# Passing the hidden-step semaphore of the expert window as an argument on the vector engine, with several long lines rewrapped

A Trainium2 kernel in raw Bass, reviewed for correctness before it was run.

## The reference

~~~python
import math
import jax, jax.numpy as jnp
from jax import lax
import numpy as np
D_MODEL = 1024
BATCH = 1
SEQ = 512
DEPTH = 2
MEM_LEN = 256
HEAD_DIM = 64
DA_HEADS = 4
DA_V_DIM = 2 * HEAD_DIM
GQ_HEADS = 8
GQ_KV_HEADS = 2
GQ_REP = GQ_HEADS // GQ_KV_HEADS
MX_HEADS = 4
MX_HEAD_DIM = 128
BRANCH_W = 512
N_BRANCHES = 3
GRID_W = 64
ROPE_THETA = 10000.0
Q_BLOCK = 128
NORM_EPS = 1e-6
N_GROUPS = 4
EXPERTS_PER_GROUP = 8
N_EXPERTS = N_GROUPS * EXPERTS_PER_GROUP
TOP_K = 2
D_EXPERT = 512
MOE_BLOCK = 128
IN_WIDTHS = (DA_HEADS * 2 * HEAD_DIM,
             DA_HEADS * 2 * HEAD_DIM,
             DA_HEADS * DA_V_DIM,
             GQ_HEADS * HEAD_DIM,
             GQ_KV_HEADS * HEAD_DIM,
             GQ_KV_HEADS * HEAD_DIM,
             MX_HEADS * MX_HEAD_DIM,
             N_BRANCHES * D_MODEL)
D_IN = sum(IN_WIDTHS)
kernel_name = 'hybrid_diffattn_axialgqa_memxattn_hiermoe'
F32 = jnp.float32
def rms_norm(x, g):
    xf = x.astype(F32)
    y = xf * lax.rsqrt(jnp.mean(xf * xf, axis=-1, keepdims=True) + NORM_EPS)
    return (y * g.astype(F32)).astype(x.dtype)
def rope_angles_1d(S):
    pos = jnp.arange(S, dtype=F32)
    inv = ROPE_THETA ** (-jnp.arange(0, HEAD_DIM, 2, dtype=F32) / HEAD_DIM)
    return pos[:, None] * inv[None, :]
def rope_angles_axial(S):
    rows = S // GRID_W
    row = jnp.broadcast_to(jnp.arange(rows, dtype=F32)[:, None], (rows, GRID_W)).reshape(-1)
    col = jnp.broadcast_to(jnp.arange(GRID_W, dtype=F32)[None, :], (rows, GRID_W)).reshape(-1)
    axis_dim = HEAD_DIM // 2
    inv = ROPE_THETA ** (-jnp.arange(0, axis_dim, 2, dtype=F32) / axis_dim)
    return jnp.concatenate([row[:, None] * inv, col[:, None] * inv], axis=-1)
def apply_rope(x, ang):
    S, half = ang.shape
    shape = (S,) + (1,) * (x.ndim - 3) + (half,)
    c = jnp.cos(ang).reshape(shape)
    s = jnp.sin(ang).reshape(shape)
    xf = x.astype(F32)
    x1, x2 = xf[..., :half], xf[..., half:]
    return jnp.concatenate([x1 * c - x2 * s, x2 * c + x1 * s], axis=-1).astype(x.dtype)
def to_blocks(t):
    B, S = t.shape[:2]
    return t.reshape((B, S // Q_BLOCK, Q_BLOCK) + t.shape[2:]).swapaxes(0, 1)
def from_blocks(t):
    nb, B, qb = t.shape[:3]
    return t.swapaxes(0, 1).reshape((B, nb * qb) + t.shape[3:])
def diff_attention(q, k, v, lam):
    scale = HEAD_DIM ** -0.5
    def one_block(qb):
        s = jnp.einsum('bqhcd,bkhcd->bhcqk', qb, k).astype(F32) * scale
        p = jax.nn.softmax(s, axis=-1)
        a = p[:, :, 0] - lam * p[:, :, 1]
        return jnp.einsum('bhqk,bkhe->bqhe', a.astype(v.dtype), v)
    return from_blocks(lax.map(one_block, to_blocks(q)))
def gqa_attention(q, k, v):
    scale = HEAD_DIM ** -0.5
    def one_block(qb):
        s = jnp.einsum('bqnrd,bsnd->bnrqs', qb, k).astype(F32) * scale
        p = jax.nn.softmax(s, axis=-1)
        return jnp.einsum('bnrqs,bsnd->bqnrd', p.astype(v.dtype), v)
    return from_blocks(lax.map(one_block, to_blocks(q)))
def memory_attention(q, k, v):
    s = jnp.einsum('bqhe,bmhe->bhqm', q, k).astype(F32) * (MX_HEAD_DIM ** -0.5)
    p = jax.nn.softmax(s, axis=-1)
    return jnp.einsum('bhqm,bmhe->bqhe', p.astype(v.dtype), v)
def hier_route(t, w_rg, b_rg, w_re, b_re):
    g_prob = jax.nn.softmax((t @ w_rg + b_rg).astype(F32), axis=-1)
    g_idx = jnp.argmax(g_prob, axis=-1)
    g_p = jnp.max(g_prob, axis=-1)
    e_logits = (t @ w_re + b_re).astype(F32).reshape(-1, N_GROUPS, EXPERTS_PER_GROUP)
    in_group = jnp.take_along_axis(e_logits, g_idx[:, None, None], axis=1)[:, 0]
    e_prob = jax.nn.softmax(in_group, axis=-1)
    top_p, top_i = lax.top_k(e_prob, TOP_K)
    top_p = top_p / jnp.sum(top_p, axis=-1, keepdims=True)
    weights = g_p[:, None] * top_p
    experts = (g_idx[:, None] * EXPERTS_PER_GROUP + top_i).astype(jnp.int32)
    return experts, weights
def moe_forward(t, experts, weights, w_gate, w_up, w_down):
    T, D = t.shape
    A = T * TOP_K
    P = A + N_EXPERTS * MOE_BLOCK
    NB = P // MOE_BLOCK
    flat_e = experts.reshape(-1)
    flat_tok = jnp.arange(A, dtype=jnp.int32) // TOP_K
    flat_w = weights.reshape(-1)
    order = jnp.argsort(flat_e)
    se, stok, sw = flat_e[order], flat_tok[order], flat_w[order]
    counts = jnp.bincount(flat_e, length=N_EXPERTS)
    starts = jnp.cumsum(counts) - counts
    padded = (counts + MOE_BLOCK - 1) // MOE_BLOCK * MOE_BLOCK
    pends = jnp.cumsum(padded)
    pstarts = pends - padded
    dest = pstarts[se] + (jnp.arange(A, dtype=jnp.int32) - starts[se])
    buf = jnp.zeros((P, D), t.dtype).at[dest].set(t[stok])
    block_start = jnp.arange(NB, dtype=jnp.int32) * MOE_BLOCK
    block_e = jnp.minimum(jnp.searchsorted(pends, block_start, side='right'), N_EXPERTS - 1)
    def run(args):
        xb, e = args
        hid = jax.nn.silu(xb @ w_gate[e]) * (xb @ w_up[e])
        return hid @ w_down[e]
    ybuf = lax.map(run, (buf.reshape(NB, MOE_BLOCK, D), block_e)).reshape(P, D)
    y = ybuf[dest] * sw[:, None].astype(t.dtype)
    return jax.ops.segment_sum(y, stok, num_segments=T)
def setup_inputs(seed: int = 0) -> dict:
    key = jax.random.key(seed)
    ks = jax.random.split(key, 32)
    def nrm(k, shape, scale):
        return jax.random.normal(k, shape, F32) * scale
    def gain(k, shape):
        return 1.0 + 0.02 * jax.random.normal(k, shape, F32)
    D = D_MODEL
    return {
        'x': nrm(ks[0], (BATCH, SEQ, D), 1.0),
        'mem': nrm(ks[1], (BATCH, MEM_LEN, D), 1.0),
        'mem_norm_g': gain(ks[2], (D,)),
        'w_mem_kv': nrm(ks[3], (D, 2 * MX_HEADS * MX_HEAD_DIM), D ** -0.5),
        'norm1_g': gain(ks[4], (DEPTH, D)),
        'w_in': nrm(ks[5], (DEPTH, D, D_IN), D ** -0.5),
        'lam_q1': nrm(ks[6], (DEPTH, HEAD_DIM), 0.1),
        'lam_k1': nrm(ks[7], (DEPTH, HEAD_DIM), 0.1),
        'lam_q2': nrm(ks[8], (DEPTH, HEAD_DIM), 0.1),
        'lam_k2': nrm(ks[9], (DEPTH, HEAD_DIM), 0.1),
        'subln_g': gain(ks[10], (DEPTH, DA_V_DIM)),
        'q_norm_g': gain(ks[11], (DEPTH, HEAD_DIM)),
        'k_norm_g': gain(ks[12], (DEPTH, HEAD_DIM)),
        'w_up_a': nrm(ks[13], (DEPTH, BRANCH_W, D), BRANCH_W ** -0.5),
        'w_up_b': nrm(ks[14], (DEPTH, BRANCH_W, D), BRANCH_W ** -0.5),
        'w_up_c': nrm(ks[15], (DEPTH, BRANCH_W, D), BRANCH_W ** -0.5),
        'w_out': nrm(ks[16], (DEPTH, D, D), D ** -0.5),
        'norm2_g': gain(ks[17], (DEPTH, D)),
        'w_router_group': nrm(ks[18], (DEPTH, D, N_GROUPS), D ** -0.5),
        'b_router_group': nrm(ks[19], (DEPTH, N_GROUPS), 0.01),
        'w_router_expert': nrm(ks[20], (DEPTH, D, N_EXPERTS), D ** -0.5),
        'b_router_expert': nrm(ks[21], (DEPTH, N_EXPERTS), 0.01),
        'w_exp_gate': nrm(ks[22], (DEPTH, N_EXPERTS, D, D_EXPERT), D ** -0.5),
        'w_exp_up': nrm(ks[23], (DEPTH, N_EXPERTS, D, D_EXPERT), D ** -0.5),
        'w_exp_down': nrm(ks[24], (DEPTH, N_EXPERTS, D_EXPERT, D), D_EXPERT ** -0.5),
        'final_norm_g': gain(ks[25], (D,)),
    }
def reference(x, mem, mem_norm_g, w_mem_kv, norm1_g, w_in, lam_q1, lam_k1, lam_q2, lam_k2,
              subln_g, q_norm_g, k_norm_g, w_up_a, w_up_b, w_up_c, w_out, norm2_g,
              w_router_group, b_router_group, w_router_expert, b_router_expert,
              w_exp_gate, w_exp_up, w_exp_down, final_norm_g):
    B, S, D = x.shape
    ang_1d = rope_angles_1d(S)
    ang_2d = rope_angles_axial(S)
    split_idx = [int(i) for i in np.cumsum(IN_WIDTHS)[:-1]]
    mem_kv = rms_norm(mem, mem_norm_g) @ w_mem_kv
    mk, mv = jnp.split(mem_kv, 2, axis=-1)
    M = mem.shape[1]
    mk = mk.reshape(B, M, MX_HEADS, MX_HEAD_DIM)
    mv = mv.reshape(B, M, MX_HEADS, MX_HEAD_DIM)
    for l in range(DEPTH):
        h = rms_norm(x, norm1_g[l])
        proj = h @ w_in[l]
        aq, ak, av, bq, bk, bv, cq, gl = jnp.split(proj, split_idx, axis=-1)
        lam_init = 0.8 - 0.6 * math.exp(-0.3 * l)
        lam = (jnp.exp(jnp.sum(lam_q1[l].astype(F32) * lam_k1[l].astype(F32)))
               - jnp.exp(jnp.sum(lam_q2[l].astype(F32) * lam_k2[l].astype(F32))) + lam_init)
        aq = apply_rope(aq.reshape(B, S, DA_HEADS, 2, HEAD_DIM), ang_1d)
        ak = apply_rope(ak.reshape(B, S, DA_HEADS, 2, HEAD_DIM), ang_1d)
        av = av.reshape(B, S, DA_HEADS, DA_V_DIM)
        oa = diff_attention(aq, ak, av, lam)
        oa = rms_norm(oa, subln_g[l]) * (1.0 - lam_init)
        bq = apply_rope(rms_norm(bq.reshape(B, S, GQ_HEADS, HEAD_DIM), q_norm_g[l]), ang_2d)
        bk = apply_rope(rms_norm(bk.reshape(B, S, GQ_KV_HEADS, HEAD_DIM), k_norm_g[l]), ang_2d)
        bq = bq.reshape(B, S, GQ_KV_HEADS, GQ_REP, HEAD_DIM)
        bv = bv.reshape(B, S, GQ_KV_HEADS, HEAD_DIM)
        ob = gqa_attention(bq, bk, bv)
        oc = memory_attention(cq.reshape(B, S, MX_HEADS, MX_HEAD_DIM), mk, mv)
        ya = oa.reshape(B, S, BRANCH_W) @ w_up_a[l]
        yb = ob.reshape(B, S, BRANCH_W) @ w_up_b[l]
        yc = oc.reshape(B, S, BRANCH_W) @ w_up_c[l]
        g = jax.nn.sigmoid(gl.astype(F32)).astype(x.dtype).reshape(B, S, N_BRANCHES, D)
        merged = g[:, :, 0] * ya + g[:, :, 1] * yb + g[:, :, 2] * yc
        x = x + merged @ w_out[l]
        h2 = rms_norm(x, norm2_g[l]).reshape(B * S, D)
        experts, weights = hier_route(h2, w_router_group[l], b_router_group[l],
                                      w_router_expert[l], b_router_expert[l])
        y = moe_forward(h2, experts, weights, w_exp_gate[l], w_exp_up[l], w_exp_down[l])
        x = x + y.reshape(B, S, D)
    return rms_norm(x, final_norm_g)
_drawn_inputs = setup_inputs
def setup_inputs(seed=0):
    import zlib
    import numpy as np
    out = dict(_drawn_inputs(seed))
    spreads = {}
    factors = {'mem_norm_g': 4.774,
     'q_norm_g': 5.048,
     'k_norm_g': 5.954,
     'b_router_group': 4.12,
     'b_router_expert': 3.202,
     'final_norm_g': 7.845,
     'lam_q2': 4.334,
     'subln_g': 2.837}
    for name, (base, spread) in spreads.items():
        noise = np.random.default_rng([zlib.crc32(name.encode()), seed]).standard_normal(out[name].shape)
        drawn = base * np.exp(spread * noise) if base else spread * noise
        out[name] = __import__('jax').numpy.asarray(drawn.astype(out[name].dtype))
    for name, factor in factors.items():
        out[name] = (out[name] * factor).astype(out[name].dtype)
    return out
~~~

## The kernel before

This version passed the check below.

Parts that the change does not touch are left out, as marked.

~~~python
import math
from contextlib import ExitStack
import numpy as np
import concourse.bass as bass
from concourse import mybir
F32 = mybir.dt.float32
F32R = mybir.dt.float32r
I32 = mybir.dt.int32
ALU = mybir.AluOpType
ACT = mybir.ActivationFunctionType
AX = mybir.AxisListType
P = 128
D = 1024
SEQ = 512
DEPTH = 2
MEM = 256
HD = 64
GRID_W = 64
EPS = 1e-6
NG, EPG = 4, 8
NE = NG * EPG
TOPK = 2
FE = 512
KT = D // P
TT = SEQ // P
SLOTS = SEQ * TOPK
CAP = 84
MAXOV = SLOTS // CAP
NSMALL = 13 * DEPTH + 9
QW = 256
NQ = SLOTS // QW
AQ, AK, AV, BQ, BK, BV, CQ, GL = 0, 512, 1024, 1536, 2048, 2176, 2304, 2816
RING = 6
MEM_SLOTS = (5, 4)
DENSE_PANELS = (
    ("in", AQ, 512, "dv", 8), ("in", AK, 512, "dv", 8), ("in", AV, 512, "da", 8),
    ("in", GL, 512, "da", 4), ("in", GL + 512, 512, "da", 4), ("up", 0, 0, "dv", 8),
    ("in", BQ, 512, "da", 8), ("in", BK, 256, "da", 4),
    ("in", GL + 1024, 512, "da", 4), ("in", GL + 1536, 512, "da", 4), ("up", 1, 0, "dv", 8),
    ("in", CQ, 512, "da", 4),
    ("in", GL + 2048, 512, "da", 4), ("in", GL + 2560, 512, "da", 4), ("up", 2, 0, "dv", 8),
    ("out", 0, 512, "dv", 8), ("out", 512, 512, "dv", 8),
)
ND = len(DENSE_PANELS)
PANEL_AT = {n: j for j, n in enumerate(("aq", "ak", "av", "gate0", "", "up0", "bq", "bkv", "gate1", "", "up1",
                                        "cq", "gate2", "", "up2", "out0", "out1")) if n}
PER_DV = sum(n for *_, kind, n in DENSE_PANELS if kind == "dv")
PER_DA = sum(n for *_, kind, n in DENSE_PANELS if kind == "da")
FIRST_DA = 6
UPS_DV = [sum(p[4] for p in DENSE_PANELS[:PANEL_AT[f"up{br}"] + 1] if p[3] == "dv") for br in range(3)]
CW = 256
CHUNKS = [(j, c) for j, p in enumerate(DENSE_PANELS) for c in range(p[2] // CW if p[0] != "up" else 2)]
NC = len(CHUNKS)
def chunks_of(name):
    return [n for n, (j, _) in enumerate(CHUNKS) if j == PANEL_AT[name]]
ACT_HIGH = [n for name in ("ak", "av", "bq", "cq", "out0", "out1") for n in chunks_of(name)]
# ... lines 57 to 61 left out
DRING = 2
PARTS_SLOT, LOW_SLOT, GATE_SLOT = 2, 4, 5
EXPERT_SLOTS = ((5, 1, 0), (3, 2, 4))
OVER_SLOTS = (5, 3, 2)
# ... lines 66 to 68 left out
ITEMS = [(br, j, t) for br in range(3) for j in (range(4) if br < 2 else range(2)) for t in range(TT)]
BRANCH_ITEMS = [[n for n, it in enumerate(ITEMS) if it[0] == br] for br in range(3)]
NI = len(ITEMS)
# ... lines 72 to 74 left out
def _build(nc, ctx, a, out):
    def sem(name):
        return ctx.enter_context(nc.semaphore(name))
    def sb(name, shape, dt=F32):
        return ctx.enter_context(nc.sbuf_tensor(name, shape, dt))
    KB = 1024
    arena_kb = 78
    base = -(-nc.sbuf_base // 64) * 64
    sb("arena", [P, (arena_kb * KB + base - nc.sbuf_base) // 4])
    ring_base = -(-nc.sbuf_base // 64) * 64
    sb("ring_space", [P, RING * 4096 + (ring_base - nc.sbuf_base) // 4])
    ring = [nc.alloc_sbuf_tensor_at(f"ring{i}", [P, 4096], F32, offset=ring_base + i * 16 * KB) for i in range(RING)]
    xres = sb("xres", [P, TT, D])
    ident = sb("ident", [P, P])
# ... lines 89 to 91 left out
    sinA = sb("sinA", [P, TT, 2, 32])
    cosB = sb("cosB", [P, TT, 32])
    sinB = sb("sinB", [P, TT, 2, 32])
    memkT = sb("memkT", [P, 4, MEM])
    memv = sb("memv", [P, 2, 512])
    router_w = sb("router_w", [P, DEPTH, KT, NG + NE])
    router_b = sb("router_b", [P, DEPTH, NG + NE])
    gcols = sb("gcols", [P, 2 * DEPTH + 1, KT])
    subg = sb("subg", [P, DEPTH])
    qg = sb("qg", [P, DEPTH, 2, HD])
    laminit = sb("laminit", [P, DEPTH, 2])
    lamd = sb("lamd", [P, 2 * DEPTH])
    lam = sb("lam", [P, DEPTH])
    eps = sb("eps", [P, 1])
    ss = sb("ss", [P, TT])
    std = sb("std", [P, TT])
    rstd = sb("rstd", [P, TT])
    mx = sb("mx", [P, 4])
    nbias = sb("nbias", [P, 4])
    rowsum = sb("rowsum", [P, 4])
    rsum = sb("rsum", [P, 4])
    hsq = sb("hsq", [P, 4 * TT])
    hss = sb("hss", [P, 2, 4])
    hstd = sb("hstd", [P, 2, 4])
    hr = sb("hr", [P, 4])
    sidx = sb("sidx", [1, NE], I32)
    ovn = sb("ovn", [1, 1], I32)
    ove = sb("ove", [1, MAXOV], I32)
    ovs = sb("ovs", [1, MAXOV], I32)
    destf = sb("destf", [P, 2, TT])
    desth = sb("desth", [P, 2, TT])
    desti = sb("desti", [P, 2, TT], I32)
    wts = sb("wts", [P, 2, TT])
    def at(name, shape, kb, dt=F32):
        size = 4 * int(np.prod(shape[1:]))
        assert kb * KB + size <= arena_kb * KB, name
        return nc.alloc_sbuf_tensor_at(name, shape, dt, offset=base + int(kb * KB))
    gates_s = nc.alloc_sbuf_tensor_at("gates_s", [P, KT, SEQ], F32, offset=ring_base + GATE_SLOT * 16 * KB)
    lamv = at("lamv", [P, 4 * DEPTH, HD], 40)
    hT = at("hT", [P, KT, SEQ], 0)
    memx = at("memx", [P, 2, D], 16)
    qT = at("qT", [P, 4, SEQ], 16)
    kT = at("kT", [P, 4, SEQ], 24)
    bv = at("bv", [P, TT, P], 32)
    av = at("av", [P, TT, 512], 32)
    oT = at("oT", [P, 4, SEQ], 40)
    hH = at("hH", [P, KT, SEQ], 0, F32R)
    hL = nc.alloc_sbuf_tensor_at("hL", [P, KT, SEQ], F32R, offset=ring_base + LOW_SLOT * 16 * KB)
    wH = [nc.alloc_sbuf_tensor_at(f"wH{i}", [P, KT, CW], F32R, offset=ring_base + (PARTS_SLOT + i) * 16 * KB) for i in range(2)]
    wL = [nc.alloc_sbuf_tensor_at(f"wL{i}", [P, KT, CW], F32R, offset=ring_base + ((PARTS_SLOT + i) * 16 + 8) * KB) for i in range(2)]
    mergedT = at("mergedT", [P, KT, SEQ], 48)
    oH = [at(f"oH{i}", [P, SEQ], kb, F32R) for i, kb in enumerate((64, 66, 72, 74))]
    oL = at("oL", [P, 4, SEQ], 40, F32R)
    o_tok = at("o_tok", [P, 4 * TT, P], 48)
    junk_a = at("junk_a", [P, P], 56)
    prob = at("prob", [P, 4, 512], 64)
    xn = at("xn", [P, 2, D], 48)
    scaledT = at("scaledT", [P, 2, KT, P], 56)
    roped = at("roped", [P, 2, CW], 64)
    raw = at("raw", [P, 2, CW], 68)
    tmp = at("tmp", [P, 512], 70)
    pT = at("pT", [P, 2, 4, P], 72)
    junk = at("junk", [P, D], 72)
    foldc = at("foldc", [P, 2, TT, 2, 32], 72)
    folds = at("folds", [P, 2, TT, 2, 32], 74)
    iota = at("iota", [P, QW], 76)
    hsT = at("hsT", [P, KT, SLOTS + CAP], 16)
    xnH = at("xnH", [P, TT, D], 52, F32R)
    xnL = at("xnL", [P, TT, D], 0, F32R)
    pick = at("pick", [P, 2, TT, QW], 68, F32R)
    gate_s = at("gate_s", [P, 2, 4, CAP], 52)
    hidH = at("hidH", [P, 2, 4, CAP], 55, F32R)
    hidL = at("hidL", [P, 2, 4, CAP], 58, F32R)
    ysb = at("ysb", [P, D], 61)
    dH = [at(f"dH{i}", [P, D], kb, F32R) for i, kb in enumerate((0, 4, 8))]
    dL = [at(f"dL{i}", [P, D], kb, F32R) for i, kb in enumerate((12, 66, 70))]
    gath = at("gath", [P, 2 * TT, D], 16)
    lg = at("lg", [P, TT, NG + NE], 16)
    em = at("em", [P, TT, NE], 17)
    cand = at("cand", [P, TT, NE], 17.5)
    sel1 = at("sel1", [P, TT, NE], 18)
    sel2 = at("sel2", [P, TT, NE], 18.5)
    gt = at("gt", [P, TT, NG], 19)
    gsel = at("gsel", [P, TT, NG], 19.25)
    first = sb("first", [P, NE])
    slotno = sb("slotno", [1, MAXOV])
    m1 = sb("m1", [P, TT])
    m2 = sb("m2", [P, TT])
    gp = sb("gp", [P, TT])
    ex = sb("ex", [P, TT])
    cnt = at("cnt", [P, NE], 51)
    incl = at("incl", [P, NE], 51.25)
    start = at("start", [P, NE], 51.5)
    ovc = at("ovc", [1, 4, NE], 68)
    ovr = at("ovr", [1, 6, MAXOV], 69)
    ovt = at("ovt", [1, 3, MAXOV, NE], 70)
    bank = [ctx.enter_context(nc.psum_tensor(f"bank{i}", [P, 512], F32)) for i in range(8)]
    ybuf = nc.dram_tensor("ybuf", [SLOTS + CAP, D], F32, kind="Internal").ap()
    consts_in = sem("consts_in")
# ... lines 191 to 208 left out
    dv_done = sem("dv_done")
    dv_free = sem("dv_free")
    da_done = sem("da_done")
    da_free = sem("da_free")
    rope_ready = sem("rope_ready")
    tr_done = sem("tr_done")
    tr_out = sem("tr_out")
    hss_done = sem("hss_done")
    hstd_done = sem("hstd_done")
    s_done = sem("s_done")
    bias_ready = sem("bias_ready")
    exp_done = sem("exp_done")
    p_ready = sem("p_ready")
    pt_done = sem("pt_done")
    pt_out = sem("pt_out")
    pv_done = sem("pv_done")
    o_out = sem("o_out")
    sub_scaled = sem("sub_scaled")
    sub_turned = sem("sub_turned")
    sq_root = sem("sq_root")
    sub_out = sem("sub_out")
    o_high = sem("o_high")
    o_split = sem("o_split")
    raw_ready = sem("raw_ready")
    gate_ready = sem("gate_ready")
    merged = sem("merged")
    lg_done = sem("lg_done")
    gd_ready = sem("gd_ready")
    gexp_done = sem("gexp_done")
    sel_ready = sem("sel_ready")
    rank_done = sem("rank_done")
    tab_ready = sem("tab_ready")
    starts_ready = sem("starts_ready")
    xn_high = sem("xn_high")
    split_ready = sem("split_ready")
    pick_ready = sem("pick_ready")
    perm_done = sem("perm_done")
    perm_out = sem("perm_out")
    pad_done = sem("pad_done")
    gate_done = sem("gate_done")
    silu_done = sem("silu_done")
    up_done = sem("up_done")
    hid_done = sem("hid_done")
    hid_steps = sem("hid_steps")
    down_done = sem("down_done")
    down_high = sem("down_high")
    down_split = sem("down_split")
    y_out = sem("y_out")
    y_stored = sem("y_stored")
    ov = [{n: sem(f"ov_{n}{l}") for n in ("l0", "l1", "l2", "gate", "silu", "up", "hid", "steps", "high", "split", "down", "yout", "store", "over")}
          for l in range(DEPTH)]
    y_all = sem("y_all")
    gathered = [sem(f"gathered{i}") for i in range(2 * TT)]
    combined = sem("combined")
    fin = sem("fin")
    out_sem = sem("out_sem")
    vs = sem("vs")
    asm = sem("asm")
    lam_d = sem("lam_d")
    lam_e = sem("lam_e")
    fing_in = sem("fing_in")
    fing = at("fing", [P, D], 48)
    yfin = at("yfin", [P, 2, D], 52)
    block = ctx.enter_context(nc.Block())
    def wait(eng, s, n):
        if not isinstance(n, int) or n > 0:
            eng.wait_ge(s, n)
    def used(l, j, c=None):
        kind, n = used_after(l, j, c)
        return (dv_done if kind == "dv" else da_done), n
    def split_at(l, n):
        return (first_split, 2 * (l - 1) + n + 1) if l and n < 2 else (split_done, NC * l - 2 * l + n + 1)
    def chunk_of(l, n):
        j, ch = CHUNKS[n]
        s, count = dense_slot(l, j)
        if DENSE_PANELS[j][0] == "up":
            w = ring[s][:].rearrange("p (k c) -> p k c", k=4)[:, :, 2 * ch * CW:2 * (ch + 1) * CW]
        else:
            w = wide(ring[s], DENSE_PANELS[j][2])[:, :, ch * CW:(ch + 1) * CW]
        return w, (loaded[s], 16 * count)
    def parts_of(n):
        H, L = wH[n % 2][:], wL[n % 2][:]
        if DENSE_PANELS[CHUNKS[n][0]][0] == "up":
            H, L = (x.rearrange("p k c -> p (k c)").rearrange("p (k c) -> p k c", k=4) for x in (H, L))
        return H, L
    def act_high_at(l, n):
        return act_high, len(ACT_HIGH) * l + ACT_HIGH.index(n) + 1
    def panel_free(l, j):
        return split_at(l, sum(q <= j for q, _ in CHUNKS) - 1)
    def slot_free(l, s):
        if s == GATE_SLOT:
            return dv_free, PER_DV * l + UPS_DV[2]
        if s == LOW_SLOT:
            return used(l, ND - 1)
        if s >= PARTS_SLOT:
            return used(l, *CHUNKS[max(n for n in range(NC) if n % 2 == s - PARTS_SLOT)])
        return panel_free(l, max(j for j in range(ND) if j % DRING == s))
    def wide(t, c):
        return t[:, 0:KT * c].rearrange("p (k c) -> p k c", k=KT)
    @block.sync
    def _(sp):
# ... lines 310 to 365 left out
        for l in range(DEPTH):
            dense_loads(l, range(DRING, ND))
            def expert_loads(i):
                for b in range(2):
                    e = 2 * i + b
                    ei = slice(e, e + 1) if isinstance(e, int) else bass.ds(e, 1)
                    for k, w in enumerate((a["w_exp_gate"], a["w_exp_up"], a["w_exp_down"])):
# ... lines 373 to 375 left out
                        else:
                            E = NE * l + e - 2
                            sp.wait_ge(*((gate_done, E + 1), (up_done, 2 * E + 2), (down_split, 4 * E + 4))[k])
                        sp.dma_start(ring[s][:].rearrange("p (k c) -> p k c", c=w.shape[3]),
                                     w[l, ei].rearrange("e (k p) c -> p (e k) c", p=P)).then_inc(exp_loaded[s], 16)
# ... lines 381 to 385 left out
            with sp.If(nov > 0):
                with sp.Fori(0, nov) as i:
                    e = sp.value_load(ove[0:1, bass.ds(i, 1)], min_val=0, max_val=NE - 1)
                    for k, w in enumerate((a["w_exp_gate"], a["w_exp_up"], a["w_exp_down"])):
                        s = OVER_SLOTS[k]
                        o = ov[l]
                        sp.wait_ge(*((gate_done, NE * (l + 1) - 1), (gate_done, NE * (l + 1)), (up_done, 2 * NE * (l + 1)))[k])
                        sp.wait_ge(*((o["gate"], i + 1), (o["up"], 2 * i + 2), (o["down"], 4 * i + 4))[k])
                        sp.dma_start(ring[s][:].rearrange("p (k c) -> p k c", c=w.shape[3]),
                                     w[l, bass.ds(e, 1)].rearrange("e (k p) c -> p (e k) c", p=P)
                                     ).then_inc(ov[l][f"l{k}"], 16)
            sp.nop()
            if l + 1 < DEPTH:
# ... lines 399 to 404 left out
    def _(pool):
        own_high = 0
        for l in range(DEPTH):
            for n in range(2 if l else 0, NC):
# ... lines 409 to 412 left out
                H, L = parts_of(n)
# ... lines 414 to 435 left out
    def _(pe):
        cnt_ = {"dv": 0, "da": 0, "tr": 0, "perm": 0, "chunk": 0}
        def chunk():
            n = cnt_["chunk"]
            cnt_["chunk"] += 1
            pe.wait_ge(*split_at(n // NC, n % NC))
            return wH[n % NC % 2], wL[n % NC % 2]
        def product(dst, lhs, rhs, k, n=KT):
            (lH, lL), (rH, rL) = lhs, rhs
# ... lines 445 to 481 left out
        def by_tokens(kind, chunks, between):
            for ch in range(chunks):
                H, L = chunk()
                for t in range(TT):
                    tok = slice(t * P, (t + 1) * P)
                    split_dense(kind, lambda k: (hH[:, k, tok], hL[:, k, tok]), lambda k: (H[:, k, :], L[:, k, :]), CW)
                    between(TT * ch + t)
        def by_features(groups):
            for f in range(groups):
                if f % 2 == 0:
                    H, L = chunk()
                cols = slice(f % 2 * P, (f % 2 + 1) * P)
                split_dense("da", lambda k: (H[:, k, cols], L[:, k, cols]), lambda k: (hH[:, k, :], hL[:, k, :]), 512)
        def attention(l, br):
# ... lines 496 to 511 left out
            def gate_part(q):
                for x in range(64 // len(items) * q, 64 // len(items) * (q + 1)):
# ... lines 514 to 518 left out
                    H, L = (w[:, k, f % 2 * P:(f % 2 + 1) * P] for w in gate_w[0])
# ... lines 520 to 559 left out
        def ups(l, br):
            at_branch = 12 * l + 4 * br
            for f in range(KT):
                if f % 4 == 0:
                    H, L = (w[:].rearrange("p k c -> p (k c)").rearrange("p (k c) -> p k c", k=4) for w in chunk())
# ... lines 565 to 574 left out
        for l in range(DEPTH):
            pe.sem_inc(ov[l]["gate"], 1)
            pe.sem_inc(ov[l]["up"], 2)
            pe.sem_inc(ov[l]["down"], 4)
        norm_transposes("mem", range(2))
        pe.wait_ge(nt_out, 2)
# ... lines 581 to 588 left out
        for l in range(DEPTH):
# ... lines 590 to 654 left out
            def expert(i, b):
                E = NE * l + b + 2 * i
# ... lines 657 to 660 left out
                one_expert(s0, wg, wu, b, [(exp_loaded[s], 16 * (NE // 2 * l + i + 1)) for s in panels[:2]],
                           silu_free=(silu_done, E - 1), hid_free=(hid_done, 2 * (E - 1)), hid_at=(hid_done, 2 * E),
                           y_free=(y_out, 2 * E), split_at=(down_split, 4 * E), done=(gate_done, up_done, down_done))
            def one_expert(s0, wg, wu, b, arrive, silu_free, hid_free, hid_at, y_free, split_at, done):
                wgv, wuv = wide(wg, 512), wide(wu, 512)
# ... lines 666 to 681 left out
                for f in range(4):
# ... lines 683 to 685 left out
                    H, L = dH[f % 3], dL[f % 3]
                    for h in range(2):
                        y, cols = bank[4 + h][0:CAP, :], slice(h * 512, (h + 1) * 512)
                        pe.matmul(y, hidH[:, b, f, :], H[:, cols], start=(f == 0), stop=False)
                        pe.matmul(y, hidH[:, b, f, :], L[:, cols], start=False, stop=False)
                        mm = pe.matmul(y, hidL[:, b, f, :], H[:, cols], start=False, stop=(f == 3))
                    mm.then_inc(done[2], 1)
            for b in range(2):
                expert(0, b)
            with pe.Fori(1, NE // 2) as i:
                for b in range(2):
                    expert(i, b)
            o = ov[l]
            pe.wait_ge(tab_ready, l + 1)
            nov = pe.value_load(ovn[0:1, 0:1], min_val=0, max_val=MAXOV)
            with pe.If(nov > 0):
                with pe.Fori(0, nov) as i:
                    s0 = pe.value_load(ovs[0:1, bass.ds(i, 1)], min_val=0, max_val=SLOTS)
                    one_expert(s0, *(ring[slot] for slot in OVER_SLOTS[:2]), 0, [(o[f"l{k}"], 16 * i + 16) for k in range(2)],
                               silu_free=(silu_done, NE * (l + 1)), hid_free=(o["hid"], 2 * i + 2), hid_at=(o["hid"], 2 * i + 2),
                               y_free=(o["yout"], 2 * i + 2), split_at=(o["split"], 4 * i), done=(o["gate"], o["up"], o["down"]))
                    pe.wait_ge(o["down"], 4 * i + 8)
            pe.wait_ge(down_done, 4 * NE * (l + 1))
            pe.sem_inc(o["over"], 1)
    @block.scalar
    def _(act):
# ... lines 712 to 816 left out
        for l in range(DEPTH):
# ... lines 818 to 827 left out
            for i in range(2 * TT):
                dense_out(av[:, i % TT, i // TT * CW:(i // TT + 1) * CW], CW)
                if i == 0:
                    turned_tile(4 * TT - 1)
# ... lines 832 to 843 left out
            for i in range(3 * TT):
# ... lines 845 to 855 left out
                wait(act, hss_done, 3 * TT * l + i)
                act.activation(tmp[:, CW:CW + w], raw[:, i % 2, 0:w], ACT.Square).then_inc(raw_ready, 1)
                own(raw_ready)
                act.wait_ge(hss_done, 3 * TT * l + i + 1)
# ... lines 860 to 870 left out
                dense_out(av[:, h, :], 512)
            attention(l, 2)
            high_heads()
            sigmoids()
            high_chunks(l, chunks_of("out0") + chunks_of("out1"))
            squares(("n2", l), TT, lambda t: xres[:, t, :], lambda t: act.wait_ge(dv_free, PER_DV * (l + 1) - TT + t + 1))
            act.wait_ge(nt_out, norm_tiles["n2", l] + TT)
            for t in range(TT):
                act.activation(xnH[:, t, :], xres[:, t, :], ACT.Copy, scale=rstd[:, t:t + 1]).then_inc(xn_high, 1)
                own(xn_high)
            act.wait_ge(gd_ready, 2 * l + 1)
            act.activation(gt[:], gt[:], ACT.Exp).then_inc(gexp_done, 1)
            own(gexp_done)
            act.wait_ge(gd_ready, 2 * l + 2)
            act.activation(ex[:], m2[:], ACT.Exp).then_inc(gexp_done, 1)
            own(gexp_done)
            for q in range(NQ):
                for k in range(KT):
                    g = (NQ * l + q) * KT + k
                    act.wait_ge(perm_done, g + 1)
                    act.activation(hsT[:, k, q * QW:(q + 1) * QW], bank[4 + g % 4][:, 0:QW], ACT.Copy,
                                   scale=gcols[:, 2 * l + 1, k:k + 1]).then_inc(perm_out, 1)
                    own(perm_out)
            act.wait_ge(starts_ready, l + 1)
            def window(b, s0, down_w, arrive, gate_at, hid_at, down_at, high, silu, y, stored, store):
                wd = down_w[:].rearrange("p (k c) -> p k c", k=4)
                def high_part(f):
                    wait(act, down_at[0], down_at[1] + (0, -2, -1, 1)[f])
                    act.activation(dH[f % 3][:], wd[:, f, :], ACT.Copy).then_inc(high, 1)
                act.wait_ge(*arrive)
                for f in range(3):
                    high_part(f)
                act.wait_ge(*gate_at)
                wait(act, *hid_at)
                act.activation(gate_s[:, b], bank[b][:, 0:4 * CAP].rearrange("p (f c) -> p f c", f=4), ACT.Silu).then_inc(silu, 1)
                high_part(3)
                act.wait_ge(down_at[0], down_at[1] + 4)
                for s in stored:
                    wait(act, *s)
                for h in range(2):
                    act.activation(ysb[0:CAP, h * 512:(h + 1) * 512], bank[4 + h][0:CAP, :], ACT.Copy).then_inc(y[0], 1)
                act.wait_ge(y[0], y[1] + 2)
                act.dma_start(ybuf[bass.ds(s0, CAP), :], ysb[0:CAP, :]).then_inc(store, 16)
            def expert(i, b):
                E = NE * l + 2 * i + b
                s0 = act.value_load(sidx[0:1, bass.ds(2 * i + b, 1)] if not isinstance(i, int) else sidx[0:1, b:b + 1],
                                    min_val=0, max_val=SLOTS)
                slot = EXPERT_SLOTS[b][2]
                window(b, s0, ring[slot], (exp_loaded[slot], 16 * (NE // 2 * l + i + 1)), (gate_done, E + 1),
                       (hid_done, 2 * (E - 1)), (down_done, 4 * E), down_high, silu_done, (y_out, 2 * E), [(y_stored, 16 * E)], y_stored)
            for b in range(2):
                expert(0, b)
            with act.Fori(1, NE // 2) as i:
                for b in range(2):
                    expert(i, b)
            act.wait_ge(tab_ready, l + 1)
            o = ov[l]
            act.sem_inc(o["yout"], 2)
            act.sem_inc(o["store"], 16)
            nov = act.value_load(ovn[0:1, 0:1], min_val=0, max_val=MAXOV)
            with act.If(nov > 0):
                with act.Fori(0, nov) as i:
                    s0 = act.value_load(ovs[0:1, bass.ds(i, 1)], min_val=0, max_val=SLOTS)
                    window(0, s0, ring[OVER_SLOTS[2]], (o["l2"], 16 * i + 16), (o["gate"], i + 2), (o["hid"], 2 * i + 2),
                           (o["down"], 4 * i + 4), o["high"], o["silu"], (o["yout"], 2 * i + 2),
                           [(y_stored, 16 * NE * (l + 1)), (o["store"], 16 * i + 16)], o["store"])
            if l + 1 < DEPTH:
                act.wait_ge(o["over"], 1)
                for n in range(2):
                    w, arrived = chunk_of(l + 1, n)
                    act.wait_ge(*arrived)
                    act.activation(wH[n][:], w, ACT.Copy).then_inc(first_high, 1)
            act.wait_ge(y_stored, 16 * NE * (l + 1))
            act.wait_ge(o["store"], 16 * nov + 16)
            act.sem_inc(y_all, 1)
        squares("fin", TT, lambda t: xres[:, t, :], lambda t: act.wait_ge(combined, (DEPTH - 1) * TT + t + 1))
    @block.vector
    def _(dve):
        c = {"dv": 0, "vs": 0, "rope": 0}
        made = {}
        def own(s):
            made[s.name] = made.get(s.name, 0) + 1
            dve.wait_ge(s, made[s.name])
        def v(ins):
            c["vs"] += 1
            ins.then_inc(vs, 1)
            dve.wait_ge(vs, c["vs"])
        def norm(key, nt, src, gcol, dst, ready=lambda t: None, between=lambda t: None):
            g0 = norm_tiles[key]
            def normalise(t):
                g = g0 + t
                ready(t)
                dve.wait_ge(std_done, g + 1)
                v(dve.reciprocal(rstd[:, t:t + 1], std[:, t:t + 1]))
                wait(dve, nt_done, g - 1)
                dve.tensor_scalar(xn[:, g % 2, :], src(t), rstd[:, t:t + 1], None, ALU.mult).then_inc(xn_ready, 1)
                own(xn_ready)
            def columns(t):
                g = g0 + t
# ... lines 970 to 1095 left out
        for l in range(DEPTH):
            def rope_a(i):
# ... lines 1098 to 1101 left out
                wait(dve, tr_done, r - 1)
                rotate(b[:, 0:CW], cosA[:, t].unsqueeze(1).unsqueeze(1).broadcast_to([P, 4, 2, 32]), sinA[:, t], 4,
                       roped[:, r % 2, :], True).then_inc(rope_ready, 1)
                own(rope_ready)
# ... lines 1106 to 1128 left out
            def head_sums(i):
                nh = 4 if i < 2 * TT else 2
                dve.wait_ge(raw_ready, 3 * TT * l + i + 1)
                dve.tensor_reduce(hss[:, i % 2, 0:nh], tmp[:, CW:CW + nh * HD].rearrange("p (h c) -> p h c", c=HD),
                                  AX.X, ALU.add).then_inc(hss_done, 1)
                own(hss_done)
# ... lines 1135 to 1166 left out
            def add_out(n, t):
                b = take_dense()
                xs = xres[:, t, n * CW:(n + 1) * CW]
                dve.tensor_tensor(xs, xs, b[:, 0:CW], ALU.add).then_inc(dv_free, 1)
                own(dv_free)
            for n in range(3):
# ... lines 1173 to 1228 left out
                v(dve.tensor_scalar(desth[:], destf[:], float(-q * QW), None, ALU.add))
                if q >= 2:
                    dve.wait_ge(perm_done, (NQ * l + q - 1) * KT)
                for t in range(TT):
                    ins = dve.tensor_scalar(pick[:, q % 2, t, :], iota[:], desth[:, 0, t:t + 1], None, ALU.is_equal)
                v(ins)
                for t in range(TT):
                    ins = dve.scalar_tensor_tensor(out=pick[:, q % 2, t, :], in0=iota[:], scalar=desth[:, 1, t:t + 1],
                                                   in1=pick[:, q % 2, t, :].bitcast(F32),
                                                   op0=ALU.is_equal, op1=ALU.add)
                ins.then_inc(pick_ready, 1)
                own(pick_ready)
                if q == 1:
                    v(dve.tensor_scalar(m1[:], ex[:], 1.0, None, ALU.add))
                    v(dve.reciprocal(m1[:], m1[:]))
                    v(dve.tensor_tensor(wts[:, 0], gp[:], m1[:], ALU.mult))
                    v(dve.tensor_tensor(wts[:, 1], wts[:, 0], ex[:], ALU.mult))
            dve.wait_ge(perm_done, NQ * KT * (l + 1))
            c0, s0, e0 = cnt[0:1], start[0:1], incl[0:1]
            n_ov, cum, exc, t_ = (ovc[:, q] for q in range(4))
            v(dve.tensor_scalar(n_ov, c0, float(CAP), None, ALU.is_gt))
            for q in range(2, SEQ // CAP + 1):
                v(dve.tensor_scalar(t_, c0, float(CAP * q), None, ALU.is_gt))
                v(dve.tensor_tensor(n_ov, n_ov, t_, ALU.add))
            v(dve.tensor_tensor_scan(cum, ones[0:1, 0:NE], n_ov, 0.0, ALU.mult, ALU.add))
            v(dve.tensor_tensor(exc, cum, n_ov, ALU.subtract))
            full = [1, MAXOV, NE]
            T0, T1, T2 = (ovt[:, q] for q in range(3))
            sl = slotno[:].unsqueeze(2).broadcast_to(full)
            def per_e(x):
                return x.unsqueeze(1).broadcast_to(full)
            v(dve.tensor_tensor(T0, per_e(cum), sl, ALU.is_le))
            v(dve.tensor_reduce(ovr[:, 0], T0, AX.X, ALU.add))
            v(dve.tensor_tensor(T1, per_e(exc), sl, ALU.is_le))
            v(dve.tensor_tensor(T1, T1, T0, ALU.subtract))
            for q, x in ((1, s0), (2, e0), (3, exc)):
                v(dve.tensor_tensor(T2, T1, per_e(x), ALU.mult))
                v(dve.tensor_reduce(ovr[:, q], T2, AX.X, ALU.add))
            v(dve.tensor_tensor(ovr[:, 4], slotno[:], ovr[:, 3], ALU.subtract))
            v(dve.tensor_scalar(ovr[:, 4], ovr[:, 4], 1.0, float(CAP), ALU.add, ALU.mult))
            v(dve.tensor_tensor(ovr[:, 4], ovr[:, 4], ovr[:, 1], ALU.add))
            v(dve.tensor_scalar(ovr[:, 2], ovr[:, 2], float(-CAP), None, ALU.add))
            v(dve.tensor_tensor(ovr[:, 4], ovr[:, 4], ovr[:, 2], ALU.min))
            v(dve.tensor_scalar(ovr[:, 4], ovr[:, 4], 0.0, None, ALU.max))
            v(dve.tensor_scalar(ovr[:, 0], ovr[:, 0], float(NE - 1), None, ALU.min))
            dve.tensor_copy(ovs[:], ovr[:, 4])
            dve.tensor_copy(ove[:], ovr[:, 0])
            v(dve.tensor_copy(ovn[:], cum[:, NE - 1:NE]))
            dve.sem_inc(tab_ready, 1)
            def window(b, down_w, high_at, split, down_at, silu_at, up_at, hid_sem, made_at):
                wd = down_w[:].rearrange("p (k c) -> p k c", k=4)
                def low_part(f):
                    dve.wait_ge(high_at[0], high_at[1] + f + 1)
                    wait(dve, down_at[0], down_at[1] + (0, -2, -1, 1)[f])
                    dve.tensor_tensor(dL[f % 3][:], wd[:, f, :], dH[f % 3][:].bitcast(F32), ALU.subtract).then_inc(split, 1)
                for f in range(3):
                    low_part(f)
                dve.wait_ge(*silu_at)
                for h in range(2):
                    fs = slice(2 * h, 2 * h + 2)
                    dve.wait_ge(up_at[0], up_at[1] + h + 1)
                    dve.tensor_tensor(gate_s[:, b, fs, :], gate_s[:, b, fs, :],
                                      bank[2 + 4 * b + h][:, 0:2 * CAP].rearrange("p (f c) -> p f c", f=2),
                                      ALU.mult).then_inc(hid_whole, 1)
                    dve.wait_ge(hid_whole, made_at + 2 * h + 1)
                    dve.tensor_copy(hidH[:, b, fs, :], gate_s[:, b, fs, :]).then_inc(hid_whole, 1)
                    dve.wait_ge(hid_whole, made_at + 2 * h + 2)
                    dve.tensor_tensor(hidL[:, b, fs, :], gate_s[:, b, fs, :], hidH[:, b, fs, :].bitcast(F32),
                                      ALU.subtract).then_inc(hid_sem, 1)
                low_part(3)
            def expert(i, b):
                E = NE * l + 2 * i + b
                window(b, ring[EXPERT_SLOTS[b][2]], (down_high, 4 * E), down_split, (down_done, 4 * E),
                       (silu_done, E + 1), (up_done, 2 * E), hid_done, 4 * E)
            hid_whole = hid_steps
            for b in range(2):
                expert(0, b)
            with dve.Fori(1, NE // 2) as i:
                for b in range(2):
                    expert(i, b)
            o = ov[l]
            hid_whole = o["steps"]
            dve.sem_inc(o["hid"], 2)
            nov = dve.value_load(ovn[0:1, 0:1], min_val=0, max_val=MAXOV)
            with dve.If(nov > 0):
                with dve.Fori(0, nov) as i:
                    window(0, ring[OVER_SLOTS[2]], (o["high"], 4 * i), o["split"], (o["down"], 4 * i + 4),
                           (o["silu"], i + 1), (o["up"], 2 * i + 2), o["hid"], 4 * i)
            dve.nop()
            if l + 1 < DEPTH:
                for n in range(2):
                    w, _ = chunk_of(l + 1, n)
                    dve.wait_ge(first_high, 2 * l + n + 1)
                    dve.tensor_tensor(wL[n][:], w, wH[n][:].bitcast(F32), ALU.subtract).then_inc(first_split, 1)
        for t in range(TT):
            combine_ahead(DEPTH - 1, t)
            if t == 0:
                dve.wait_ge(fing_in, 16)
            dve.wait_ge(std_done, norm_tiles["fin"] + t + 1)
            v(dve.reciprocal(rstd[:, t:t + 1], std[:, t:t + 1]))
            wait(dve, out_sem, 16 * (t - 1))
            dve.scalar_tensor_tensor(out=yfin[:, t % 2, :], in0=xres[:, t, :], scalar=rstd[:, t:t + 1], in1=fing[:],
                                     op0=ALU.mult, op1=ALU.mult).then_inc(fin, 1)
            own(fin)
_INS = ("x", "mem", "mem_norm_g", "w_mem_kv", "norm1_g", "w_in", "lam_q1", "lam_k1", "lam_q2", "lam_k2",
        "subln_g", "q_norm_g", "k_norm_g", "w_up_a", "w_up_b", "w_up_c", "w_out", "norm2_g",
        "w_router_group", "b_router_group", "w_router_expert", "b_router_expert",
        "w_exp_gate", "w_exp_up", "w_exp_down", "final_norm_g")
def _constants():
    pos = np.arange(SEQ, dtype=np.float32)
    inv = (10000.0 ** (-np.arange(0, HD, 2, dtype=np.float32) / HD)).astype(np.float32)
    ang_a = pos[:, None] * inv
    inv = (10000.0 ** (-np.arange(0, HD // 2, 2, dtype=np.float32) / (HD // 2))).astype(np.float32)
    ang_b = np.concatenate([(pos // GRID_W)[:, None] * inv, (pos % GRID_W)[:, None] * inv], 1)
    made = {}
    for n, ang in (("a", ang_a), ("b", ang_b)):
        ang = ang.astype(np.float32).astype(np.float64)
        made["cos_" + n] = np.cos(ang)
        made["sin_" + n] = np.concatenate([-np.sin(ang), np.sin(ang)], 1)
    li = [0.8 - 0.6 * math.exp(-0.3 * l) for l in range(DEPTH)]
    made["lam_init"] = np.array([[x for l in li for x in (l, 1.0 - l)]])
    made["ident"] = np.eye(P)
    made["upper"] = np.triu(np.ones((P, P)), 1)
    made["iota"] = np.arange(QW)[None]
    made["first"] = (NE - np.arange(NE))[None]
    return {k: np.ascontiguousarray(v, np.float32) for k, v in made.items()}
def kernel(**inputs):
    import concourse.bacc as bacc
    from concourse.bass_utils import run_bass_kernel_spmd
    nc = bacc.Bacc("TRN2", target_bir_lowering=False, num_devices=1)
    given = {n: np.ascontiguousarray(inputs[n]) for n in _INS} | _constants()
    arrays, aps = {}, {}
    for name, arr in given.items():
        arrays[f"in_{name}"] = arr
        aps[name] = nc.dram_tensor(f"in_{name}", arr.shape, mybir.dt.from_np(arr.dtype), kind="ExternalInput").ap()
    result = nc.dram_tensor("result", (1, SEQ, D), F32, kind="ExternalOutput").ap()
    build(nc, aps, result)
# ... lines 1366 to 1368 left out
~~~

## The change

The vector engine's expert window splits each hidden activation into a high and a low F32R part, and counts its own steps on a semaphore so that each step waits for the one before. The change gives `window` that semaphore and its base count as the parameters `steps` and `steps_at`, replacing a closure name that was rebound between the regular experts and the overflow loop. Regular experts pass `hid_steps` and the overflow loop passes `o["steps"]`. Three other long statements are rewrapped with no change of content.

~~~diff
--- before.py
+++ after.py
@@ -137,9 +137,10 @@
     oT = at("oT", [P, 4, SEQ], 40)
     hH = at("hH", [P, KT, SEQ], 0, F32R)
     hL = nc.alloc_sbuf_tensor_at("hL", [P, KT, SEQ], F32R, offset=ring_base + LOW_SLOT * 16 * KB)
     wH = [nc.alloc_sbuf_tensor_at(f"wH{i}", [P, KT, CW], F32R, offset=ring_base + (PARTS_SLOT + i) * 16 * KB) for i in range(2)]
-    wL = [nc.alloc_sbuf_tensor_at(f"wL{i}", [P, KT, CW], F32R, offset=ring_base + ((PARTS_SLOT + i) * 16 + 8) * KB) for i in range(2)]
+    wL = [nc.alloc_sbuf_tensor_at(f"wL{i}", [P, KT, CW], F32R,
+                                  offset=ring_base + ((PARTS_SLOT + i) * 16 + 8) * KB) for i in range(2)]
     mergedT = at("mergedT", [P, KT, SEQ], 48)
     oH = [at(f"oH{i}", [P, SEQ], kb, F32R) for i, kb in enumerate((64, 66, 72, 74))]
     oL = at("oL", [P, 4, SEQ], 40, F32R)
     o_tok = at("o_tok", [P, 4 * TT, P], 48)
@@ -254,9 +255,10 @@
     down_high = sem("down_high")
     down_split = sem("down_split")
     y_out = sem("y_out")
     y_stored = sem("y_stored")
-    ov = [{n: sem(f"ov_{n}{l}") for n in ("l0", "l1", "l2", "gate", "silu", "up", "hid", "steps", "high", "split", "down", "yout", "store", "over")}
+    ov = [{n: sem(f"ov_{n}{l}") for n in ("l0", "l1", "l2", "gate", "silu", "up", "hid", "steps", "high", "split",
+                            "down", "yout", "store", "over")}
           for l in range(DEPTH)]
     y_all = sem("y_all")
     gathered = [sem(f"gathered{i}") for i in range(2 * TT)]
     combined = sem("combined")
@@ -916,9 +918,10 @@
                 s0 = act.value_load(sidx[0:1, bass.ds(2 * i + b, 1)] if not isinstance(i, int) else sidx[0:1, b:b + 1],
                                     min_val=0, max_val=SLOTS)
                 slot = EXPERT_SLOTS[b][2]
                 window(b, s0, ring[slot], (exp_loaded[slot], 16 * (NE // 2 * l + i + 1)), (gate_done, E + 1),
-                       (hid_done, 2 * (E - 1)), (down_done, 4 * E), down_high, silu_done, (y_out, 2 * E), [(y_stored, 16 * E)], y_stored)
+                       (hid_done, 2 * (E - 1)), (down_done, 4 * E), down_high, silu_done, (y_out, 2 * E),
+                       [(y_stored, 16 * E)], y_stored)
             for b in range(2):
                 expert(0, b)
             with act.Fori(1, NE // 2) as i:
                 for b in range(2):
@@ -1274,9 +1277,9 @@
             dve.tensor_copy(ovs[:], ovr[:, 4])
             dve.tensor_copy(ove[:], ovr[:, 0])
             v(dve.tensor_copy(ovn[:], cum[:, NE - 1:NE]))
             dve.sem_inc(tab_ready, 1)
-            def window(b, down_w, high_at, split, down_at, silu_at, up_at, hid_sem, made_at):
+            def window(b, down_w, high_at, split, down_at, silu_at, up_at, hid_sem, steps, steps_at):
                 wd = down_w[:].rearrange("p (k c) -> p k c", k=4)
                 def low_part(f):
                     dve.wait_ge(high_at[0], high_at[1] + f + 1)
                     wait(dve, down_at[0], down_at[1] + (0, -2, -1, 1)[f])
@@ -1288,33 +1291,31 @@
                     fs = slice(2 * h, 2 * h + 2)
                     dve.wait_ge(up_at[0], up_at[1] + h + 1)
                     dve.tensor_tensor(gate_s[:, b, fs, :], gate_s[:, b, fs, :],
                                       bank[2 + 4 * b + h][:, 0:2 * CAP].rearrange("p (f c) -> p f c", f=2),
-                                      ALU.mult).then_inc(hid_whole, 1)
-                    dve.wait_ge(hid_whole, made_at + 2 * h + 1)
-                    dve.tensor_copy(hidH[:, b, fs, :], gate_s[:, b, fs, :]).then_inc(hid_whole, 1)
-                    dve.wait_ge(hid_whole, made_at + 2 * h + 2)
+                                      ALU.mult).then_inc(steps, 1)
+                    dve.wait_ge(steps, steps_at + 2 * h + 1)
+                    dve.tensor_copy(hidH[:, b, fs, :], gate_s[:, b, fs, :]).then_inc(steps, 1)
+                    dve.wait_ge(steps, steps_at + 2 * h + 2)
                     dve.tensor_tensor(hidL[:, b, fs, :], gate_s[:, b, fs, :], hidH[:, b, fs, :].bitcast(F32),
                                       ALU.subtract).then_inc(hid_sem, 1)
                 low_part(3)
             def expert(i, b):
                 E = NE * l + 2 * i + b
                 window(b, ring[EXPERT_SLOTS[b][2]], (down_high, 4 * E), down_split, (down_done, 4 * E),
-                       (silu_done, E + 1), (up_done, 2 * E), hid_done, 4 * E)
-            hid_whole = hid_steps
+                       (silu_done, E + 1), (up_done, 2 * E), hid_done, hid_steps, 4 * E)
             for b in range(2):
                 expert(0, b)
             with dve.Fori(1, NE // 2) as i:
                 for b in range(2):
                     expert(i, b)
             o = ov[l]
-            hid_whole = o["steps"]
             dve.sem_inc(o["hid"], 2)
             nov = dve.value_load(ovn[0:1, 0:1], min_val=0, max_val=MAXOV)
             with dve.If(nov > 0):
                 with dve.Fori(0, nov) as i:
                     window(0, ring[OVER_SLOTS[2]], (o["high"], 4 * i), o["split"], (o["down"], 4 * i + 4),
-                           (o["silu"], i + 1), (o["up"], 2 * i + 2), o["hid"], 4 * i)
+                           (o["silu"], i + 1), (o["up"], 2 * i + 2), o["hid"], o["steps"], 4 * i)
             dve.nop()
             if l + 1 < DEPTH:
                 for n in range(2):
                     w, _ = chunk_of(l + 1, n)
~~~

## The check

The check is the build for the chip, then a run in the instruction-level simulator with its race detector on. The run must end, and the outputs must be finite and agree with the reference within bounds. The ways it can end:

A. it passes
B. a data race: two accesses to the same memory (SBUF, PSUM or DRAM) that nothing orders, a PSUM bank conflict among them
C. a semaphore race: a wait that different increments can meet, or an increment or clear that is not ordered with a wait and can change what the wait sees
D. deadlock or hang: instructions wait on each other for ever, whether the build finds the cycle, the simulator stops, or the run times out
E. NaN or inf turns up in an output or on the way
F. wrong values: finite, but they differ from the reference by more than the check allows
G. a read of memory that was never written or still holds another tile's data, or an access out of bounds
H. the build refuses the kernel: no space, an operand or instruction that the hardware rules do not allow, or a check of the builder such as low-precision accumulation
I. the chip stops the program with an error

## The review, before the run

The question is whether the emitted instruction streams differ from the version that passed.

**Which semaphore each window uses (highest risk).** Before, `window` read `hid_whole` when it was called. The name was set to `hid_steps` before `expert(0, b)` and the `Fori(1, NE // 2)` body, and to `o["steps"]` before the overflow `Fori`. The bodies are traced inline under `with`, so every expert window got `hid_steps` and the overflow window got `o["steps"]`. The new calls pass exactly those objects. All three uses in the body (two `then_inc(steps, 1)`, two `wait_ge(steps, ...)`) are converted. No `hid_whole` is left in the visible code.

**Argument positions.** The signature has ten parameters: `b, down_w, high_at, split, down_at, silu_at, up_at, hid_sem, steps, steps_at`.
- The expert call gives `b`, the ring tile, `(down_high, 4 * E)`, `down_split`, `(down_done, 4 * E)`, `(silu_done, E + 1)`, `(up_done, 2 * E)`, `hid_done`, `hid_steps`, `4 * E`. That is ten, in order.
- The overflow call ends `o["hid"], o["steps"], 4 * i`, also ten and in order.

The scalar engine's own `window` has a different signature and lives in another function. Its call is only wrapped, and its last two arguments are still `[(y_stored, 16 * E)], y_stored`.

**Counts on `hid_steps`.** Each window increments it four times, twice per `h`. For expert E the waits are 4E+1, 4E+2, 4E+3 and 4E+4. E = NE·l + 2i + b runs 0..31 in layer 0 and 32..63 in layer 1, so the base at E = 32 is 128 = 32·4. The overflow loop never touches `hid_steps`, so layer 1 starts at the right value whatever `nov` is.

**Counts on `o["steps"]`.** There is one semaphore per layer, starting at 0, with four increments per trip. Trip i waits for 4i+1 to 4i+4. It needs no seed, unlike `o["hid"]`, which still gets `dve.sem_inc(o["hid"], 2)` before the loop.

**Order inside the window.** The product into `gate_s` increments `steps`. The copy to `hidH` waits for it and increments again, and the subtraction into `hidL` waits for that. The subtraction then increments `hid_sem`, on which PE waits. The chain is the old one. The Trainium skill's VectorE page says that program order alone does not make a same-engine read after a write safe, and these waits are still there.

**Buffer reuse.** `gate_s[:, b]` is overwritten by Silu only after `(hid_done, 2 * (E - 1))`, the count completed by expert E-2, which shares b. `dH` and `dL` slots are guarded by the offsets `(0, -2, -1, 1)[f]` on `down_done`. Neither is changed.

**Allocation and names.** The wrapped `wL` comprehension keeps the same offset expression and shape. The `ov` dictionary keeps fourteen names in the same order: l0, l1, l2, gate, silu, up, hid, steps, high, split, down, yout, store, over. Semaphore count and numbering are therefore unchanged. The continuation lines all sit inside open brackets, so the syntax holds.

**Shadowing.** The new parameters hide only outer names that `window` does not otherwise need. `low_part` uses `split`, `high_at`, `down_at` and `wd`, as before.

**Shapes, dtypes, numerics.** No operand, slice, bank or ALU operation changes. The F32R high/low products and the bitcasts are the same.

The place that deserves the least trust is the removal of `hid_whole`, because a use in a part not shown would raise a NameError at build. The name was bound only beside the expert windows, late in the layer loop, and both of those bindings are gone. A use elsewhere is improbable. The hunk offsets (+1, +2, +3, then +1) also account for every edited line, so nothing else moved.

Chances: A 96%, B 0.8%, C 0.9%, D 0.6%, E 0.2%, F 0.6%, G 0.3%, H 0.5%, I 0.1%.

Forecast: A.

## The result

The version passed the check.

## Which parts matter

Each of these was run through the same check:

- the change without its part at lines 258 to 258 (from `ov = [{n: sem(f"ov_{n}{l}") for n in ("l0", "l1", "l2", "gate", "silu"`) of the kernel before: passed the check

## Why

The change moves a Python binding. As far as the printed code shows, it adds and removes no wait, increment or instruction. The version before passed the check and so did this one.

**Which semaphore each window gets.** The old `window` read `hid_whole` from the enclosing function when it was called. That name was `hid_steps` while the expert windows were traced and `o["steps"]` while the overflow window was traced. The new calls name the same objects: `hid_done, hid_steps, 4 * E)` for the experts and `o["hid"], o["steps"], 4 * i)` for the overflow loop. Each call supplies ten arguments for ten parameters.

**Counts for the experts.** Each window makes four increments of `steps`, two for each `h`. For expert E the waits are 4E+1 to 4E+4, from `dve.wait_ge(steps, steps_at + 2 * h + 1)` and the `+ 2` line. A layer has 32 experts, so `hid_steps` stands at 128 after layer 0. The first expert of layer 1 has base 4·32 = 128.

**Counts for the overflow.** Each layer has its own `o["steps"]`, starting at 0. Trip i waits for 4i+1 to 4i+4 and makes four increments, so the base `4 * i` fits every trip.

**Order inside a window.** The product into `gate_s` increments `steps`, and the copy into `hidH` waits for it. The copy increments again, and the subtraction that reads `hidH` waits for that. The Trainium skill's VectorE page says that program order alone does not make it safe for a Vector instruction to read what the previous one wrote, and that a semaphore between the two removes the stale read. These are those waits.

**Reuse of `gate_s`.** For expert E the scalar engine writes `gate_s[:, b]` again only after `(hid_done, 2 * (E - 1))`. Expert E-2, the previous regular expert with that `b`, completes this count. The overflow window waits on `(o["hid"], 2 * i + 2)` instead. The change does not touch it.

**Slips that would have broken it (none was run).**
- One `hid_whole` left in the body after both bindings were deleted would be an undefined name when `window` is first traced.
- `hid_steps` in the overflow call would make the waits empty in layer 0: the semaphore already stands at 128 and trip 0 waits for 1 to 4. Each trip would also add four, so in layer 1 the experts' waits would pass early.
- `ov[l]["steps"]` in the expert call would hang layer 1. Expert 32 would wait for 129 on a semaphore of that layer holding a single increment.
- `hid_done` and `hid_steps` exchanged would give `hid_done` four increments per window instead of two. Waits such as `(hid_done, 2 * (E - 1))` would then pass too soon.

**The rewrapped lines.** The run without the part at line 258 passed, so the new layout of the `ov` list is not needed for the pass. The list holds the same fourteen names in the same order. The other two rewraps, of `wL` and of the scalar engine's `window` call, keep their expressions and were not run apart.

**What the evidence leaves open.** No run separates the new parameters from the other rewraps. The two instruction streams were not compared, so their equality is a reading of the code. The overflow window is traced at build, so its names are settled. Whether `nov` was above zero in the simulated run is not shown, so its counts at run time rest on the arithmetic above.

## On a chip

The simulator pass shows no timing of a real chip, and no chip run is shown. By the code, the explicit waits between the Vector steps remain in place; the Trainium skill's VectorE page names such a semaphore as one cure for stale reads on silicon. Whether the overflow loop ran at all depends on the routing, whose counts are not shown.

## The review in hindsight

The forecast was right. The step that decided it was to ask which object `hid_whole` named at each call, then match it to the new argument: "The new calls pass exactly those objects." The count of ten arguments against ten parameters and the base of 128 at E = 32 closed two other ways to fail.

The remaining doubt, that `hid_whole` might be used in a part not shown, was named as the least trusted place. The pass closes it for every line traced in the build. One count was wrong: "All three uses in the body" is followed by a list of four, and all four are converted. One point was left unsaid: the overflow counts were worked out, but not that a run with `nov` at zero would never exercise them.

## What to carry to other kernels

When a name that a helper takes from its enclosing scope becomes a parameter, list what the name held at each call and match it to the new argument, position by position. Then check each semaphore's increments per trip against the base passed with it, across layers and loops: here four per window, 128 per layer for the experts, and a fresh count per layer for the overflow. Keep the waits between dependent Vector instructions, because program order alone does not make such a read safe.
